# A change to a kernel

A Trainium2 kernel in Tile. Each change is traced through the code before it is run; then its result is given, and at the end why.

## The inputs

From the reference program:

~~~python
D_MODEL = 1024
BATCH = 1
SEQ = 512
DEPTH = 1
CHUNK = 64
D_POOL = D_MODEL // 2
POOL_WINDOWS = (2, 4, 8, 16)
POOL_GROUPS = len(POOL_WINDOWS)
POOL_GROUP_DIM = D_POOL // POOL_GROUPS
D_CONV = D_MODEL // 2
CONV_WIDTH = 3
D_IN = D_POOL + 3 * D_CONV + 2 * D_MODEL
N_KEYS = 128
N_EXPERTS = N_KEYS * N_KEYS
PEER_HEADS = 8
PEER_QUERY_DIM = 256
PEER_HALF = PEER_QUERY_DIM // 2
PEER_TOPK = 16
PEER_TOKEN_BLOCK = 128
RMS_EPS = 1e-6
kernel_name = "hybrid_pool_shortconv_peer_block"
_drawn_inputs = setup_inputs
def setup_inputs(seed: int = 0) -> dict:
    key = jax.random.key(seed)
    ks = jax.random.split(key, 16)
    f32 = jnp.float32
    nrm = lambda k, shape, s: jax.random.normal(k, shape, f32) * s
    L = DEPTH
    return {
        "x": nrm(ks[0], (BATCH, SEQ, D_MODEL), 1.0),
        "g_mix": 1.0 + nrm(ks[1], (L, D_MODEL), 0.02),
        "w_in": nrm(ks[2], (L, D_MODEL, D_IN), D_MODEL ** -0.5),
        "pool_group_w": nrm(ks[3], (L, POOL_GROUPS, POOL_GROUP_DIM, POOL_GROUP_DIM), POOL_GROUP_DIM ** -0.5),
        "pool_scale": 1.0 + nrm(ks[4], (L, D_POOL), 0.02),
        "conv_w": nrm(ks[5], (L, CONV_WIDTH, D_CONV), CONV_WIDTH ** -0.5),
        "w_branch_pool": nrm(ks[6], (L, D_POOL, D_MODEL), D_POOL ** -0.5),
        "w_branch_conv": nrm(ks[7], (L, D_CONV, D_MODEL), D_CONV ** -0.5),
        "w_out": nrm(ks[8], (L, D_MODEL, D_MODEL), D_MODEL ** -0.5),
        "g_ffn": 1.0 + nrm(ks[9], (L, D_MODEL), 0.02),
        "w_q": nrm(ks[10], (L, D_MODEL, PEER_HEADS * PEER_QUERY_DIM), D_MODEL ** -0.5),
        "sub_keys": nrm(ks[11], (L, PEER_HEADS, 2, N_KEYS, PEER_HALF), PEER_HALF ** -0.5),
        "expert_u": nrm(ks[12], (L, N_EXPERTS, D_MODEL), D_MODEL ** -0.5),
        "expert_v": nrm(ks[13], (L, N_EXPERTS, D_MODEL), PEER_HEADS ** -0.5),
        "g_final": 1.0 + nrm(ks[14], (D_MODEL,), 0.02),
    }
def setup_inputs(seed=0):
    import zlib
    import numpy as np
    out = dict(_drawn_inputs(seed))
    spreads = {}
    factors = {'pool_scale': 10.495, 'g_final': 23.853, 'g_ffn': 12.719}
    for name, (base, spread) in spreads.items():
        noise = np.random.default_rng([zlib.crc32(name.encode()), seed]).standard_normal(out[name].shape)
        drawn = base * np.exp(spread * noise) if base else spread * noise
        out[name] = __import__('jax').numpy.asarray(drawn.astype(out[name].dtype))
    for name, factor in factors.items():
        out[name] = (out[name] * factor).astype(out[name].dtype)
    return out
~~~

## The kernel

This version passes the check below.

~~~python
from contextlib import ExitStack
import concourse.bass as bass
import concourse.tile as tile
from concourse import mybir
from concourse._compat import with_exitstack
from concourse.masks import make_identity
F32 = mybir.dt.float32
F32R = mybir.dt.float32r
I32 = mybir.dt.int32
U32 = mybir.dt.uint32
AF = mybir.ActivationFunctionType
ALU = mybir.AluOpType
AX = mybir.AxisListType
P = 128
D = 1024
T = 512
NT = T // P
DC = D // P
H = 8
TOPK = 16
NK = 128
NC = 80
EPS = 1e-6
LOW = -3.0e38
KD = 3
TD = KD * P
U_NORM, U_HEAD, U_GATE, U_BUILD, U_END = 2, 1, 7, 6, 4
TG, IG = 32, 4
def f(ap):
    return ap.bitcast(F32)
@with_exitstack
def block_kernel(ctx: ExitStack, tc: tile.TileContext, io, out, dbg=None):
    nc = tc.nc
    dbg = dbg or {}
    def split(Hd, Ld, src, pool=False):
        nc.scalar.copy(Hd, src)
        (nc.gpsimd if pool else nc.vector).tensor_tensor(Ld, src, f(Hd), ALU.subtract)
    def mm3(o, lh, ll, rh, rl, first, last):
        nc.tensor.matmul(o, lh, rh, start=first, stop=False)
        nc.tensor.matmul(o, lh, rl, start=False, stop=False)
        nc.tensor.matmul(o, ll, rh, start=False, stop=last)
    psum = ctx.enter_context(tc.tile_pool(name="psum", bufs=1, space=bass.MemoryType.PSUM))
    def bank(i, dt=F32):
        return psum.tile([P, 512], dt, tag=f"b{i}", name=f"b{i}")
    ring = [0]
    def rbank(lo=0, hi=8):
        ring[0] += 1
        return bank(lo + ring[0] % (hi - lo))
    keep = ctx.enter_context(tc.tile_pool(name="keep", bufs=1))
    work = ctx.enter_context(tc.tile_pool(name="work", bufs=2))
    x1 = keep.tile([P, NT, D], F32, name="x1")
    for tb in range(NT):
        nc.sync.dma_start(x1[:, tb], io["x"][tb * P:(tb + 1) * P])
    gb = work.tile([P, D], F32, tag="gb", name="gb", bufs=1)
    nc.scalar.dma_start(gb, io["g_mix"][None, :].to_broadcast([P, D]))
    pscale = keep.tile([P, 4], F32, name="pscale")
    nc.scalar.dma_start(pscale, io["pool_scale"])
    cw = keep.tile([P, 12], F32, name="cw")
    nc.scalar.dma_start(cw, io["conv_w"])
    ident = keep.tile([P, P], F32, name="ident")
    make_identity(nc, ident)
    iota = keep.tile([P, P], F32, name="iota")
    nc.gpsimd.iota(iota, pattern=[[1, P]], base=0, channel_multiplier=0, allow_small_or_imprecise_dtypes=True)
    rcnt = keep.tile([P, 4, 16], F32, name="rcnt")
    for g, w in enumerate((2, 4, 8, 16)):
        nc.vector.tensor_scalar(rcnt[:, g], iota[:, :16], 1.0, float(w), op0=ALU.add, op1=ALU.min)
    nc.vector.reciprocal(rcnt, rcnt)
    rank0 = keep.tile([P, TOPK], F32, name="rank0")
    nc.vector.tensor_scalar(rank0, iota[:, :TOPK], 2.0, 1.0, op0=ALU.mult, op1=ALU.max)
    ones = keep.tile([P, NT * TOPK], U32, name="ones")
    nc.vector.memset(ones, 1)
    thirty = keep.tile([P, NT * TOPK], U32, name="thirty")
    nc.vector.memset(thirty, 30)
    def rms(x_tb, junk):
        st = work.tile([P, 4], F32, tag="rms", name="st", bufs=4)
        nc.scalar.activation(junk, x_tb, AF.Square, accum_out=st[:, 0:1])
        nc.vector.tensor_scalar(st[:, 1:2], st[:, 0:1], 1.0 / D, EPS, op0=ALU.mult, op1=ALU.add)
        nc.scalar.activation(st[:, 2:3], st[:, 1:2], AF.Sqrt)
        nc.vector.reciprocal(st[:, 2:3], st[:, 2:3])
        nc.vector.tensor_tensor(st[:, 3:4], st[:, 2:3], st[:, 2:3], ALU.mult)
        nc.vector.tensor_tensor(st[:, 3:4], st[:, 3:4], st[:, 1:2], ALU.mult)
        nc.vector.tensor_scalar(st[:, 3:4], st[:, 3:4], -0.5, 1.5, op0=ALU.mult, op1=ALU.add)
        nc.vector.tensor_tensor(st[:, 3:4], st[:, 3:4], st[:, 2:3], ALU.mult)
        return st[:, 3:4]
    def norm(tb, g, dst=None):
        xg = dst if dst is not None else work.tile([P, D], F32, tag="xg", name="xg", bufs=2)
        r = rms(x1[:, tb], xg)
        nc.vector.scalar_tensor_tensor(xg, x1[:, tb], r, g, op0=ALU.mult, op1=ALU.mult)
        return xg
    def norm_T(tb, xg, hH, hL, banks):
        ts = slice(tb * P, (tb + 1) * P)
        for q in range(2):
            b = banks[q] if banks else rbank()
            for c in range(4):
                nc.tensor.transpose(b[:, c * P:(c + 1) * P], xg[:, (4 * q + c) * P:(4 * q + c + 1) * P], ident)
            split(hH[:, 4 * q:4 * q + 4, ts], hL[:, 4 * q:4 * q + 4, ts], b.rearrange("p (c t) -> p c t", c=4))
    wpool = tc.alloc_tile_pool(name="wpool", bufs=2, side="right", reuse_waits="tile")
    fpool = tc.alloc_tile_pool(name="fpool", bufs=1, reuse_waits="tile")
    nw = [0]
    def load_w(src, n, m):
        raw = wpool.tile([P, n, m], F32, tag="raw", name="raw")
        wh = wpool.tile([P, n, m], F32R, tag="wh", name="wh")
        wl = wpool.tile([P, n, m], F32R, tag="wl", name="wl")
        nc.sync.dma_start(raw, src)
        nw[0] += 1
        split(wh, wl, raw, pool=nw[0] % 2 == 0)
        return wh, wl
    hH = keep.tile([P, DC, T], F32R, tag="hH", name="hH")
    hL = keep.tile([P, DC, T], F32R, tag="hL", name="hL")
    for tb in range(NT):
        norm_T(tb, norm(tb, gb), hH, hL, None)
    w_in = io["w_in"].rearrange("(k p) m -> p k m", p=P)
    def z_pair(col):
        return load_w(w_in[:, :, col:col + 256], DC, 256)
    def z_chunk(w, u):
        o = rbank()
        for k in range(DC):
            mm3(o, w[0][:, k, u * P:(u + 1) * P], w[1][:, k, u * P:(u + 1) * P], hH[:, k], hL[:, k], k == 0, k == DC - 1)
        return o
    pHL = fpool.tile([P, 2, 4, T], F32R, name="pHL")
    pH, pL = pHL[:, 0], pHL[:, 1]
    yH = fpool.tile([P, 4, T], F32R, name="yH")
    yL = fpool.tile([P, 4, T], F32R, name="yL")
    mH = fpool.tile([P, DC, T], F32R, name="mH")
    mL = fpool.tile([P, DC, T], F32R, name="mL")
    gw = wpool.tile([P, 4, P], F32, tag="raw", name="gw")
    nc.sync.dma_start(gw, io["pool_group_w"].rearrange("g c d -> c g d"))
    gwH = fpool.tile([P, 4, P], F32R, tag="sg", name="gwH", bufs=4)
    gwL = fpool.tile([P, 4, P], F32R, tag="sg", name="gwL", bufs=4)
    split(gwH, gwL, gw)
    for g, w in enumerate((2, 4, 8, 16)):
        if g % 2 == 0:
            wz = z_pair(g * P)
        z = z_chunk(wz, g % 2)
        u = fpool.tile([P, T], F32, tag="u", name="u", bufs=2)
        nc.scalar.copy(u, z)
        s = u
        step = 1
        while step < w:
            s2 = fpool.tile([P, T], F32, tag="s", name="s2", bufs=2)
            nc.vector.tensor_copy(s2[:, :step], s[:, :step])
            nc.vector.tensor_tensor(s2[:, step:], s[:, step:], s[:, :T - step], ALU.add)
            s, step = s2, step * 2
        p = fpool.tile([P, T], F32, tag="p", name="p", bufs=2)
        nc.vector.tensor_tensor(p[:, :16], s[:, :16], rcnt[:, g], ALU.mult)
        nc.vector.tensor_tensor(p[:, :16], p[:, :16], u[:, :16], ALU.subtract)
        nc.vector.scalar_tensor_tensor(p[:, 16:], s[:, 16:], 1.0 / w, u[:, 16:], op0=ALU.mult, op1=ALU.subtract)
        qH = fpool.tile([P, T], F32R, tag="sg", name="qH", bufs=4)
        qL = fpool.tile([P, T], F32R, tag="sg", name="qL", bufs=4)
        split(qH, qL, p)
        o = rbank()
        mm3(o, gwH[:, g], gwL[:, g], qH, qL, True, True)
        nc.scalar.activation(pH[:, g], o, AF.Copy, scale=pscale[:, g:g + 1])
        nc.vector.scalar_tensor_tensor(pL[:, g], o, pscale[:, g:g + 1], f(pH[:, g]), op0=ALU.mult, op1=ALU.subtract)
    for hf in range(2):
        wc = z_pair(512 + hf * 256)
        wv = z_pair(1536 + hf * 256)
        us = []
        for e in range(2):
            zc = z_chunk(wc, e)
            cs = fpool.tile([P, T], F32, tag="u", name="cs", bufs=2)
            nc.scalar.copy(cs, zc)
            us.append(cs)
        for e in range(2):
            zv = z_chunk(wv, e)
            up = fpool.tile([P, T + 2], F32, tag="up", name="up", bufs=2)
            nc.vector.memset(up[:, 0:2], 0.0)
            nc.vector.tensor_tensor(up[:, 2:], zv, us[e], ALU.mult)
            g = hf * 2 + e
            y = fpool.tile([P, T], F32, tag="s", name="y", bufs=2)
            nc.vector.tensor_scalar(y, up[:, 0:T], cw[:, g:g + 1], None, op0=ALU.mult)
            for k in (1, 2):
                nc.vector.scalar_tensor_tensor(y, up[:, k:k + T], cw[:, 4 * k + g:4 * k + g + 1], y, op0=ALU.mult, op1=ALU.add)
            us[e] = y
        wb = z_pair(1024 + hf * 256)
        for e in range(2):
            zb = z_chunk(wb, e)
            p = fpool.tile([P, T], F32, tag="p", name="yb", bufs=2)
            nc.vector.tensor_tensor(p, zb, us[e], ALU.mult)
            split(yH[:, hf * 2 + e], yL[:, hf * 2 + e], p)
    w_bp = io["w_branch_pool"].rearrange("(k p) m -> p k m", p=P)
    w_bc = io["w_branch_conv"].rearrange("(k p) m -> p k m", p=P)
    def branch(w, aH, aL, u):
        o = rbank()
        for k in range(4):
            mm3(o, w[0][:, k, u * P:(u + 1) * P], w[1][:, k, u * P:(u + 1) * P], aH[:, k], aL[:, k], k == 0, k == 3)
        return o
    for hf in range(4):
        sg = []
        for gate in range(2):
            w = z_pair(2048 + 1024 * gate + hf * 256)
            for e in range(2):
                z = z_chunk(w, e)
                s = fpool.tile([P, T], F32, tag="sg", name="sg", bufs=4)
                nc.scalar.activation(s, z, AF.Sigmoid)
                sg.append(s)
        wp_ = load_w(w_bp[:, :, hf * 256:(hf + 1) * 256], 4, 256)
        wc_ = load_w(w_bc[:, :, hf * 256:(hf + 1) * 256], 4, 256)
        for e in range(2):
            j = hf * 2 + e
            oa = branch(wp_, pH, pL, e)
            ob = branch(wc_, yH, yL, e)
            m = fpool.tile([P, T], F32, tag="p", name="m", bufs=2)
            t = fpool.tile([P, T], F32, tag="s", name="t", bufs=2)
            nc.vector.tensor_tensor(m, oa, sg[e], ALU.mult)
            nc.vector.tensor_tensor(t, ob, sg[2 + e], ALU.mult)
            nc.vector.tensor_tensor(m, m, t, ALU.add)
            split(mH[:, j], mL[:, j], m)
    w_o = io["w_out"].rearrange("(k p) m -> p k m", p=P)
    gb2 = work.tile([P, D], F32, tag="gb", name="gb2", bufs=1)
    nc.sync.dma_start(gb2, io["g_ffn"][None, :].to_broadcast([P, D]))
    hn = keep.tile([P, NT - KD, D], F32, name="hn")
    h2H = keep.tile([P, DC, T], F32R, tag="hH", name="h2H")
    h2L = keep.tile([P, DC, T], F32R, tag="hL", name="h2L")
    def w_out_block(wo, tb, cols):
        o = rbank()
        ts = slice(tb * P, (tb + 1) * P)
        for k in range(DC):
            w = wo[k // 4]
            mm3(o, mH[:, k, ts], mL[:, k, ts], w[0][:, k % 4], w[1][:, k % 4], k == 0, k == DC - 1)
        nc.vector.tensor_tensor(x1[:, tb, cols], o, x1[:, tb, cols], ALU.add)
    def load_wo(hf):
        cols = slice(hf * 512, (hf + 1) * 512)
        return [load_w(w_o[:, 4 * q:4 * q + 4, cols], 4, 512) for q in range(2)], cols
    wo, cols = load_wo(0)
    for tb in range(NT):
        w_out_block(wo, tb, cols)
    wo, cols = load_wo(1)
    xgs = []
    for tb in range(NT):
        w_out_block(wo, tb, cols)
        if tb >= 1:
            norm_T(tb - 1, xgs[tb - 1], h2H, h2L, None)
        xgs.append(norm(tb, gb2, hn[:, tb - KD] if tb >= KD else None))
    if "x1" in dbg:
        nc.sync.dma_start(dbg["x1"].rearrange("(n p) d -> p n d", p=P), x1)
    fpool.release()
    upool = tc.alloc_tile_pool(name="upool", bufs=2, reuse_waits="tile")
    qpool = tc.alloc_tile_pool(name="qpool", bufs=1, reuse_waits="tile")
    n_ahead = U_NORM + H * U_HEAD + U_GATE + (TD // 4 - 1) // U_BUILD + 1 + U_END
    dram = ctx.enter_context(tc.tile_pool(name="dram", bufs=1, space=bass.MemoryType.DRAM))
    Gd = dram.tile([TD // TG, P, NK, TG], F32, name="Gd")
    Ad = dram.tile([n_ahead, P, TD], F32, name="Ad")
    raws, us, hid = {}, {}, {}
    nu = [0]
    def u_load(i):
        if i < NK:
            raws[i] = upool.tile([P, DC, P], F32, tag="ur", name="ur", bufs=3)
            nc.sync.dma_start(raws[i], io["expert_ut"][i])
    def u_high(i):
        if i < NK:
            us[i] = [upool.tile([P, DC, P], F32R, tag=f"u{x}", name=f"u{x}", bufs=3) for x in "HL"]
            nc.scalar.copy(us[i][0], raws[i])
    def u_low(i, eng):
        if i < NK:
            eng.tensor_tensor(us[i][1], raws.pop(i), f(us[i][0]), ALU.subtract)
    def u_split(i, eng):
        u_high(i)
        u_low(i, eng)
    def u_mm(i):
        o = bank(i % 2)
        uH, uL = us.pop(i)
        for c in range(DC):
            mm3(o[:, :TD], uH[:, c], uL[:, c], h2H[:, c, :TD], h2L[:, c, :TD], c == 0, c == DC - 1)
        return o
    def u_act(i, o):
        a = upool.tile([P, TD], F32, tag="a", name="a", bufs=3)
        nc.scalar.activation(a, o[:, :TD], AF.Gelu)
        if i < n_ahead:
            nc.scalar.dma_start(Ad[i], a)
        else:
            hid[i] = a
    def u_tick(n=1, eng=nc.gpsimd):
        for _ in range(n):
            i = nu[0]
            nu[0] += 1
            u_load(i + 3)
            u_high(i + 2)
            if eng is not None:
                u_low(i + 2, eng)
            u_act(i, u_mm(i))
    ms = tc.manual_schedule()
    ms.__enter__()
    for i in range(3):
        u_load(i)
    for i in range(2):
        u_split(i, nc.vector)
    skT = qpool.tile([P, 2 * H, NK], F32, name="skT")
    nc.sync.dma_start(skT, io["sub_keys_t"])
    w_q = io["w_q"].rearrange("(k p) m -> p k m", p=P)
    tv = qpool.tile([P, NT, 2 * H, TOPK], F32, name="tv")
    ti = qpool.tile([P, NT, 2 * H, TOPK], U32, name="ti")
    fv = qpool.tile([P, NT, H, TOPK], F32, name="fv")
    fp = qpool.tile([P, NT, H, TOPK], U32, name="fp")
    key = [qpool.tile([P, NT, H, TOPK], F32, name=f"key{s}") for s in range(2)]
    def top16(vals, idx, src, scratch):
        lo, hi = slice(0, 8), slice(8, 16)
        for tb in order:
            nc.vector.max(vals[:, tb, lo], src[:, tb])
        for tb in order:
            nc.vector.max_index(idx[:, tb, lo], vals[:, tb, lo], src[:, tb])
        for tb in order:
            nc.vector.match_replace(scratch[:, tb], vals[:, tb, lo], src[:, tb], LOW)
        for tb in order:
            nc.vector.max(vals[:, tb, hi], scratch[:, tb])
        for tb in order:
            nc.vector.max_index(idx[:, tb, hi], vals[:, tb, hi], scratch[:, tb])
    order = [NT - 1 - i for i in range(NT)]
    cands = {}
    def load_q(h):
        raw = wpool.tile([P, DC, 256], F32, tag="raw", name="raw")
        wh = wpool.tile([P, DC, 256], F32R, tag="wh", name="wh")
        wl = wpool.tile([P, DC, 256], F32R, tag="wl", name="wl")
        nc.sync.dma_start(raw, w_q[:, :, h * 256:(h + 1) * 256])
        split(wh, wl, raw, pool=True)
        return wh, wl
    def queries(w, s):
        o = bank(2 + s)
        for k in range(DC):
            mm3(o, w[0][:, k, s * P:(s + 1) * P], w[1][:, k, s * P:(s + 1) * P], h2H[:, k], h2L[:, k], k == 0, k == DC - 1)
        q = qpool.tile([P, T], F32, tag="q", name="q", bufs=2)
        nc.scalar.copy(q, o)
        return q
    def best_keys(q, h, s):
        n = 2 * h + s
        o = bank(4 + s)
        for tb in range(NT):
            nc.tensor.matmul(o[:, tb * P:(tb + 1) * P], q[:, tb * P:(tb + 1) * P], skT[:, n], start=True, stop=True)
        sc = qpool.tile([P, NT, NK], F32, tag="sc", name="sc", bufs=2)
        nc.scalar.copy(sc, o.rearrange("p (n k) -> p n k", n=NT))
        sc2 = qpool.tile([P, NT, NK], F32, tag="sc2", name="sc2", bufs=1)
        top16(tv[:, :, n], ti[:, :, n], sc, sc2)
    def candidates(h):
        cand = qpool.tile([P, NT, NC], F32, tag="cand", name="cand", bufs=1)
        c0, a0, na, nb = 0, 0, 2, 16
        while a0 < TOPK:
            dst = cand[:, :, c0:c0 + na * nb].rearrange("p n (a b) -> p n a b", a=na)
            nc.gpsimd.tensor_tensor(dst, tv[:, :, 2 * h, a0:a0 + na][:, :, :, None].to_broadcast([P, NT, na, nb]),
                                    tv[:, :, 2 * h + 1, None, :nb].to_broadcast([P, NT, na, nb]), ALU.add)
            c0, a0 = c0 + na * nb, a0 + na
            na, nb = a0, nb // 2
        cands[h] = cand
    eqs = {}
    def best_pairs(h):
        cand = cands.pop(h)
        c2 = qpool.tile([P, NT, NC], F32, tag="c2", name="c2", bufs=1)
        top16(fv[:, :, h], fp[:, :, h], cand, c2)
        dk = [qpool.tile([P, NT, TOPK], U32, tag=f"dk{k}", name=f"dk{k}", bufs=1) for k in range(5)]
        t_, m_, q_, x_, b_ = dk
        p_ = fp[:, :, h]
        cst = lambda c: c.rearrange("p (n k) -> p n k", n=NT)
        af = qpool.tile([P, NT, TOPK], F32, tag="af", name="af", bufs=1)
        nc.vector.tensor_scalar(t_, p_, 4, None, op0=ALU.logical_shift_right)
        nc.vector.tensor_scalar(q_, p_, 15, None, op0=ALU.bitwise_and)
        nc.vector.tensor_scalar(m_, t_, 1, None, op0=ALU.max)
        nc.vector.tensor_tensor(b_, cst(thirty), m_, ALU.logical_shift_right)
        nc.vector.tensor_tensor(b_, q_, b_, ALU.bitwise_and)
        nc.vector.tensor_scalar(m_, m_, -1, 5, op0=ALU.mult, op1=ALU.add)
        nc.vector.tensor_tensor(x_, q_, m_, ALU.logical_shift_right)
        nc.vector.tensor_tensor(t_, cst(ones), t_, ALU.logical_shift_left)
        nc.vector.scalar_tensor_tensor(af, x_, 2.0, t_, op0=ALU.mult, op1=ALU.add)
        full = [P, NT, TOPK, TOPK]
        for s, (r, tab) in enumerate(((af, rank0), (b_, iota))):
            eq = qpool.tile(full, F32, tag=f"eq{s}", name="eq", bufs=1)
            nc.vector.tensor_tensor(eq, r[:, :, :, None].to_broadcast(full),
                                    tab[:, None, None, :TOPK].to_broadcast(full), ALU.is_equal)
            tf = qpool.tile([P, NT, TOPK], F32, tag="tf", name="tf", bufs=2)
            nc.vector.tensor_copy(tf, ti[:, :, 2 * h + s])
            eqs[h, s] = (eq, tf)
    def pair_mults(h):
        full = [P, NT, TOPK, TOPK]
        for s in range(2):
            eq, tf = eqs[h, s]
            nc.gpsimd.tensor_tensor(eq, eq, tf[:, :, None, :].to_broadcast(full), ALU.mult)
    def pair_keys(h):
        for s in range(2):
            nc.vector.tensor_reduce(key[s][:, :, h], eqs.pop((h, s))[0], AX.X, ALU.add)
    w = load_q(0)
    u_tick(U_NORM)
    norm_T(NT - 1, xgs[NT - 1], h2H, h2L, (bank(6), bank(7)))
    for h in range(H):
        q0 = queries(w, 0)
        if h > 0:
            best_keys(q1, h - 1, 1)
            candidates(h - 1)
        w_next = load_q(h + 1) if h + 1 < H else None
        q1 = queries(w, 1)
        best_keys(q0, h, 0)
        if h > 1:
            pair_keys(h - 2)
        if h > 0:
            best_pairs(h - 1)
        u_tick(U_HEAD)
        if h > 0:
            pair_mults(h - 1)
        w = w_next
    best_keys(q1, H - 1, 1)
    u_tick()
    candidates(H - 1)
    u_tick()
    pair_keys(H - 2)
    best_pairs(H - 1)
    u_tick(2)
    pair_mults(H - 1)
    u_tick(U_GATE - 4)
    gate = qpool.tile([P, NT, H, TOPK], F32, tag="sc2", name="gate", bufs=1)
    zs = qpool.tile([P, NT, H], F32, tag="dk0", name="zs", bufs=1)
    nc.vector.tensor_tensor(gate, fv, fv[:, :, :, 0:1].to_broadcast([P, NT, H, TOPK]), ALU.subtract)
    nc.scalar.activation(gate, gate, AF.Exp)
    nc.vector.tensor_reduce(zs, gate, AX.X, ALU.add)
    nc.vector.reciprocal(zs, zs)
    nc.vector.tensor_tensor(gate, gate, zs[:, :, :, None].to_broadcast([P, NT, H, TOPK]), ALU.mult)
    pair_keys(H - 1)
    cols = [upool.tile([P, KD, P], F32, name=f"col{s}", bufs=1) for s in range(3)]
    for s, src in enumerate((key[0], key[1], gate)):
        b = bank(2 + s)
        for tb in range(KD):
            nc.tensor.transpose(b[:, tb * P:(tb + 1) * P], src[:, tb].rearrange("p h k -> p (h k)"), ident)
        nc.scalar.copy(cols[s].rearrange("p n t -> p (n t)"), b[:, :TD])
    gidx = upool.tile([P, NT - KD, P], I32, name="gidx", bufs=1)
    ggate = upool.tile([P, NT - KD, P], F32, name="ggate", bufs=1)
    for tb in range(KD, NT):
        nc.vector.scalar_tensor_tensor(gidx[:, tb - KD], key[0][:, tb].rearrange("p h k -> p (h k)"), float(NK),
                                       key[1][:, tb].rearrange("p h k -> p (h k)"), op0=ALU.mult, op1=ALU.add)
        nc.vector.tensor_copy(ggate[:, tb - KD], gate[:, tb].rearrange("p h k -> p (h k)"))
    if "gate" in dbg:
        for nm, tl in (("gate", gate), ("key0", key[0]), ("key1", key[1])):
            nc.sync.dma_start(dbg[nm].rearrange("(n p) d -> p n d", p=P), tl.rearrange("p n h k -> p n (h k)"))
    wpool.release()
    qpool.release()
    opool = tc.alloc_tile_pool(name="opool", bufs=4, reuse_waits="tile")
    spool = tc.alloc_tile_pool(name="spool", bufs=3, side="right", reuse_waits="tile")
    for n in range(TD // 4):
        tb, t0 = divmod(4 * n, P)
        if n % U_BUILD == 0:
            u_tick(1, None)
        if 4 * n % TG == 0:
            stage = spool.tile([P, NK, TG], F32, tag="stage", name="stage")
        if n % U_BUILD == U_BUILD - 2:
            u_low(nu[0] + 1, nc.vector)
        b = bank(2 + n % 6)
        oi = opool.tile([P, 4, P], F32, tag="oi", name="oi")
        full = [P, 4, P]
        nc.vector.tensor_tensor(oi, iota[:, None, :].to_broadcast(full),
                                cols[0][:, tb, t0:t0 + 4][:, :, None].to_broadcast(full), ALU.is_equal)
        oj = opool.tile([P, 4, P], F32, tag="oj", name="oj")
        nc.vector.tensor_tensor(oj, iota[:, None, :].to_broadcast(full),
                                cols[1][:, tb, t0:t0 + 4][:, :, None].to_broadcast(full), ALU.is_equal)
        nc.gpsimd.tensor_tensor(oj, oj, cols[2][:, tb, t0:t0 + 4][:, :, None].to_broadcast(full), ALU.mult)
        for t in range(4):
            nc.tensor.matmul(b[:, t * P:(t + 1) * P], oj[:, t], oi[:, t], start=True, stop=True)
        t1 = 4 * n % TG
        nc.scalar.copy(stage[:, :, t1:t1 + 4], b.rearrange("p (t i) -> p i t", t=4))
        if t1 + 4 == TG:
            nc.sync.dma_start(Gd[4 * n // TG], stage)
    opool.release()
    spool.release()
    vpool = tc.alloc_tile_pool(name="vpool", bufs=2, reuse_waits="tile")
    vraw, vs, gts, ws, abs_ = {}, {}, {}, {}, {}
    def v_load(i):
        if i < NK:
            vraw[i] = vpool.tile([P, D], F32, tag="vr", name="vr", bufs=3)
            nc.sync.dma_start(vraw[i], io["expert_v"][i * P:(i + 1) * P])
    def g_load(i):
        if i < NK:
            if i % IG == 0:
                gt = vpool.tile([P, TD // TG, IG, TG], F32, tag="gt", name="gt")
                nc.sync.dma_start(gt.rearrange("p n i t -> p n (i t)"),
                                  Gd[:, :, i:i + IG, :].rearrange("n j i t -> j n (i t)"))
                for k in range(IG):
                    gts[i + k] = gt[:, :, k]
            if i < n_ahead:
                abs_[i] = vpool.tile([P, TD], F32, tag="ab", name="ab", bufs=3)
                nc.sync.dma_start(abs_[i], Ad[i])
    def v_split(i, pool):
        if i < NK:
            vH = vpool.tile([P, D], F32R, tag="vH", name="vH", bufs=3)
            vL = vpool.tile([P, D], F32R, tag="vL", name="vL", bufs=3)
            split(vH, vL, vraw.pop(i), pool=pool)
            vs[i] = (vH, vL)
    def weigh(i):
        if i < NK:
            a = abs_.pop(i) if i < n_ahead else hid.pop(i)
            nc.vector.tensor_tensor(a.rearrange("p (n t) -> p n t", t=TG), a.rearrange("p (n t) -> p n t", t=TG), gts.pop(i), ALU.mult)
            wH = vpool.tile([P, TD], F32R, tag="wH", name="wH")
            wL = vpool.tile([P, TD], F32R, tag="wL", name="wL")
            split(wH, wL, a)
            ws[i] = (wH, wL)
    def v_mm(i):
        wH, wL = ws.pop(i)
        vH, vL = vs.pop(i)
        for tb in range(KD):
            ts = slice(tb * P, (tb + 1) * P)
            for lw, rw, last in ((wH, vH, False), (wH, vL, False), (wL, vH, True)):
                for hf in range(2):
                    nc.tensor.matmul(acc[tb][hf], lw[:, ts], rw[:, hf * 512:(hf + 1) * 512],
                                     start=i == 0 and rw is vH and lw is wH, stop=last and i == NK - 1)
    dots = upool.tile([P, NT - KD, P], F32, name="dots", bufs=1)
    CH, LAG, GB = 16, 4, 6
    plan = []
    for g in range(NT - KD):
        for c in range(P // CH + 1):
            if c < P // CH:
                plan += [("u", g, k) for k in range(c * CH, (c + 1) * CH)]
            if c:
                plan += [("v", g, k) for k in range((c - 1) * CH, c * CH)]
    rows = {}
    n_issue, n_done = [0], [0]
    def gather_issue(upto):
        while n_issue[0] < min(upto, len(plan)):
            kind, g, k = plan[n_issue[0]]
            r = vpool.tile([P, D], F32, tag="gr", name="gr", bufs=GB)
            nc.gpsimd.indirect_dma_start(out=r, out_offset=None, in_=io["expert_u" if kind == "u" else "expert_v"],
                                         in_offset=bass.IndirectOffsetOnAxis(ap=gidx[:, g, k:k + 1], axis=0))
            rows[n_issue[0]] = r
            n_issue[0] += 1
    def gather_use(upto):
        while n_done[0] < min(upto, len(plan)):
            n = n_done[0]
            kind, g, k = plan[n]
            r = rows.pop(n)
            if kind == "u":
                nc.vector.tensor_tensor_reduce(out=r, in0=r, in1=hn[:, g], op0=ALU.mult, op1=ALU.add, scale=1.0,
                                               scalar=0.0, accum_out=dots[:, g, k:k + 1])
                if k % CH == CH - 1:
                    cs = slice(k - CH + 1, k + 1)
                    nc.scalar.activation(dots[:, g, cs], dots[:, g, cs], AF.Gelu)
                    nc.gpsimd.tensor_tensor(dots[:, g, cs], dots[:, g, cs], ggate[:, g, cs], ALU.mult)
            else:
                nc.vector.scalar_tensor_tensor(x1[:, KD + g], r, dots[:, g, k:k + 1], x1[:, KD + g], op0=ALU.mult, op1=ALU.add)
            n_done[0] += 1
    gfin = vpool.tile([P, D], F32, name="gfin", bufs=1)
    def finish(tb):
        yo = vpool.tile([P, D], F32, tag="gr", name="yo", bufs=GB)
        r = rms(x1[:, tb], yo)
        nc.vector.scalar_tensor_tensor(yo, x1[:, tb], r, gfin, op0=ALU.mult, op1=ALU.mult)
        nc.sync.dma_start(out[tb * P:(tb + 1) * P], yo)
    acc = [[bank(2 + 2 * tb + hf) for hf in range(2)] for tb in range(KD)]
    for i in range(3):
        v_load(i)
    for i in range(2):
        v_split(i, True)
    gather_issue(LAG)
    g_load(0)
    g_load(1)
    u_tick(U_END)
    assert nu[0] == n_ahead
    weigh(0)
    nc.sync.dma_start(gfin, io["g_final"][None, :].to_broadcast([P, D]))
    units = n_ahead * 0.25 + (NK - n_ahead) - 4
    spent = 0.0
    for i in range(NK):
        v_load(i + 3)
        g_load(i + 2)
        both = i + 1 >= n_ahead and i + 1 < NK
        spent += 1 if both else 0.25
        want = int(len(plan) * spent / units)
        v_split(i + 2, both or i % 2 == 0)
        if both:
            u_load(i + 4)
            u_split(i + 3, nc.vector)
            o = u_mm(i + 1)
            u_act(i + 1, o)
        v_mm(i)
        weigh(i + 1)
        gather_use(want)
        gather_issue(want + LAG)
    gather_use(len(plan))
    for tb in range(KD, NT):
        finish(tb)
    for tb in range(KD):
        for hf in range(2):
            nc.vector.tensor_tensor(x1[:, tb, hf * 512:(hf + 1) * 512], acc[tb][hf], x1[:, tb, hf * 512:(hf + 1) * 512], ALU.add)
        finish(tb)
    ms.__exit__(None, None, None)
    vpool.release()
    upool.release()
_SHAPES = {
    "x": (T, D), "g_mix": (D,), "w_in": (D, 4096), "pool_group_w": (4, P, P), "pool_scale": (P, 4), "conv_w": (P, 12),
    "w_branch_pool": (512, D), "w_branch_conv": (512, D), "w_out": (D, D), "g_ffn": (D,), "w_q": (D, 2048),
    "sub_keys_t": (P, 2 * H, NK), "expert_u": (NK * NK, D), "expert_ut": (NK, P, DC, P), "expert_v": (NK * NK, D),
    "g_final": (D,),
}
def _layout(inputs):
    import numpy as _np
    a = {n: _np.asarray(v) for n, v in inputs.items()}
    a["pool_scale"] = a["pool_scale"].reshape(4, P).T
    a["conv_w"] = a["conv_w"].reshape(12, P).T
    a["sub_keys_t"] = a.pop("sub_keys").reshape(2 * H, NK, P).transpose(2, 0, 1)
    a["expert_ut"] = a["expert_u"].reshape(NK, P, DC, P).transpose(0, 3, 2, 1)
    return {n: _np.ascontiguousarray(a[n]).reshape(s) for n, s in _SHAPES.items()}
def kernel(**inputs):
    import concourse.bacc as _bacc
    from concourse.bass_utils import run_bass_kernel_spmd as _run
    nc = _bacc.Bacc("TRN2", target_bir_lowering=False, num_devices=1)
    arrays, io = {}, {}
    for name, a in _layout(inputs).items():
        arrays[f"in_{name}"] = a
        io[name] = nc.dram_tensor(f"in_{name}", a.shape, F32, kind="ExternalInput").ap()
    out = nc.dram_tensor("out_dram", (T, D), F32, kind="ExternalOutput").ap()
    with tile.TileContext(nc) as tc:
        block_kernel(tc, io, out)
    r = _run(nc, [arrays], core_ids=[0])
    return r.results[0]["out_dram"].reshape(1, T, D)
~~~

## The check

Each version is built for the chip and then run in the instruction-level simulator with its race detector on. The run must end, and the outputs must be finite and agree with the reference within bounds. A version can fail by a data race, a semaphore race, a deadlock, NaN or inf, wrong values, a read of memory that it has not written, or a refusal by the build. The simulator fills memory that was never written with NaN and refuses most reads of bytes that still belong to an earlier tile. Tile gives a tile its slot at its first write; tiles of one tag take their slots in the order in which the code first writes them, while other ready work may be reordered; a deadlock over slots is found when the kernel is built.

## Change 1, to the kernel above

~~~diff
--- before.py
+++ after.py
@@ -24,7 +24,7 @@
 LOW = -3.0e38
 KD = 3
 TD = KD * P
-U_NORM, U_HEAD, U_GATE, U_BUILD, U_END = 2, 1, 7, 6, 4
+U_NORM, U_HEAD, U_GATE, U_BUILD, U_END = 2, (1, 1, 2, 1, 2, 1, 2, 1), 6, 6, 4
 TG, IG = 32, 4
 def f(ap):
     return ap.bitcast(F32)
@@ -48,10 +48,12 @@
         return bank(lo + ring[0] % (hi - lo))
     keep = ctx.enter_context(tc.tile_pool(name="keep", bufs=1))
     work = ctx.enter_context(tc.tile_pool(name="work", bufs=2))
+    wpool = tc.alloc_tile_pool(name="wpool", bufs=2, side="right", reuse_waits="tile")
+    fpool = tc.alloc_tile_pool(name="fpool", bufs=1, reuse_waits="tile")
     x1 = keep.tile([P, NT, D], F32, name="x1")
     for tb in range(NT):
         nc.sync.dma_start(x1[:, tb], io["x"][tb * P:(tb + 1) * P])
-    gb = work.tile([P, D], F32, tag="gb", name="gb", bufs=1)
+    gb = fpool.tile([P, D], F32, tag="gb", name="gb")
     nc.scalar.dma_start(gb, io["g_mix"][None, :].to_broadcast([P, D]))
     pscale = keep.tile([P, 4], F32, name="pscale")
     nc.scalar.dma_start(pscale, io["pool_scale"])
@@ -83,7 +85,7 @@
         nc.vector.tensor_tensor(st[:, 3:4], st[:, 3:4], st[:, 2:3], ALU.mult)
         return st[:, 3:4]
     def norm(tb, g, dst=None):
-        xg = dst if dst is not None else work.tile([P, D], F32, tag="xg", name="xg", bufs=2)
+        xg = dst if dst is not None else fpool.tile([P, D], F32, tag="xg", name="xg", bufs=2)
         r = rms(x1[:, tb], xg)
         nc.vector.scalar_tensor_tensor(xg, x1[:, tb], r, g, op0=ALU.mult, op1=ALU.mult)
         return xg
@@ -94,8 +96,6 @@
             for c in range(4):
                 nc.tensor.transpose(b[:, c * P:(c + 1) * P], xg[:, (4 * q + c) * P:(4 * q + c + 1) * P], ident)
             split(hH[:, 4 * q:4 * q + 4, ts], hL[:, 4 * q:4 * q + 4, ts], b.rearrange("p (c t) -> p c t", c=4))
-    wpool = tc.alloc_tile_pool(name="wpool", bufs=2, side="right", reuse_waits="tile")
-    fpool = tc.alloc_tile_pool(name="fpool", bufs=1, reuse_waits="tile")
     nw = [0]
     def load_w(src, n, m):
         raw = wpool.tile([P, n, m], F32, tag="raw", name="raw")
@@ -207,7 +207,7 @@
             nc.vector.tensor_tensor(m, m, t, ALU.add)
             split(mH[:, j], mL[:, j], m)
     w_o = io["w_out"].rearrange("(k p) m -> p k m", p=P)
-    gb2 = work.tile([P, D], F32, tag="gb", name="gb2", bufs=1)
+    gb2 = fpool.tile([P, D], F32, tag="gb", name="gb2")
     nc.sync.dma_start(gb2, io["g_ffn"][None, :].to_broadcast([P, D]))
     hn = keep.tile([P, NT - KD, D], F32, name="hn")
     h2H = keep.tile([P, DC, T], F32R, tag="hH", name="h2H")
@@ -237,7 +237,7 @@
     fpool.release()
     upool = tc.alloc_tile_pool(name="upool", bufs=2, reuse_waits="tile")
     qpool = tc.alloc_tile_pool(name="qpool", bufs=1, reuse_waits="tile")
-    n_ahead = U_NORM + H * U_HEAD + U_GATE + (TD // 4 - 1) // U_BUILD + 1 + U_END
+    n_ahead = U_NORM + sum(U_HEAD) + U_GATE + (TD // 4 - 1) // U_BUILD + 1 + U_END
     dram = ctx.enter_context(tc.tile_pool(name="dram", bufs=1, space=bass.MemoryType.DRAM))
     Gd = dram.tile([TD // TG, P, NK, TG], F32, name="Gd")
     Ad = dram.tile([n_ahead, P, TD], F32, name="Ad")
@@ -390,27 +390,28 @@
             pair_keys(h - 2)
         if h > 0:
             best_pairs(h - 1)
-        u_tick(U_HEAD)
-        if h > 0:
+        u_tick(U_HEAD[h])
+        if 0 < h < H - 1:
             pair_mults(h - 1)
         w = w_next
     best_keys(q1, H - 1, 1)
-    u_tick()
+    u_tick(2)
+    pair_mults(H - 2)
     candidates(H - 1)
     u_tick()
-    pair_keys(H - 2)
     best_pairs(H - 1)
-    u_tick(2)
-    pair_mults(H - 1)
-    u_tick(U_GATE - 4)
     gate = qpool.tile([P, NT, H, TOPK], F32, tag="sc2", name="gate", bufs=1)
     zs = qpool.tile([P, NT, H], F32, tag="dk0", name="zs", bufs=1)
     nc.vector.tensor_tensor(gate, fv, fv[:, :, :, 0:1].to_broadcast([P, NT, H, TOPK]), ALU.subtract)
+    pair_keys(H - 2)
+    pair_mults(H - 1)
+    u_tick()
     nc.scalar.activation(gate, gate, AF.Exp)
     nc.vector.tensor_reduce(zs, gate, AX.X, ALU.add)
     nc.vector.reciprocal(zs, zs)
     nc.vector.tensor_tensor(gate, gate, zs[:, :, :, None].to_broadcast([P, NT, H, TOPK]), ALU.mult)
     pair_keys(H - 1)
+    u_tick(U_GATE - 4)
     cols = [upool.tile([P, KD, P], F32, name=f"col{s}", bufs=1) for s in range(3)]
     for s, src in enumerate((key[0], key[1], gate)):
         b = bank(2 + s)
@@ -428,8 +429,20 @@
             nc.sync.dma_start(dbg[nm].rearrange("(n p) d -> p n d", p=P), tl.rearrange("p n h k -> p n (h k)"))
     wpool.release()
     qpool.release()
+    vpool = tc.alloc_tile_pool(name="vpool", bufs=3, reuse_waits="tile")
     opool = tc.alloc_tile_pool(name="opool", bufs=4, reuse_waits="tile")
     spool = tc.alloc_tile_pool(name="spool", bufs=3, side="right", reuse_waits="tile")
+    vraw, vs, gts, ws, abs_ = {}, {}, {}, {}, {}
+    def v_load(i):
+        if i < NK:
+            vraw[i] = vpool.tile([P, D], F32, tag="vr", name="vr", bufs=3)
+            nc.sync.dma_start(vraw[i], io["expert_v"][i * P:(i + 1) * P])
+    def v_split(i, pool):
+        if i < NK:
+            vH = vpool.tile([P, D], F32R, tag="vH", name="vH", bufs=3)
+            vL = vpool.tile([P, D], F32R, tag="vL", name="vL", bufs=3)
+            split(vH, vL, vraw.pop(i), pool=pool)
+            vs[i] = (vH, vL)
     for n in range(TD // 4):
         tb, t0 = divmod(4 * n, P)
         if n % U_BUILD == 0:
@@ -438,6 +451,10 @@
             stage = spool.tile([P, NK, TG], F32, tag="stage", name="stage")
         if n % U_BUILD == U_BUILD - 2:
             u_low(nu[0] + 1, nc.vector)
+        if TD // 4 - 12 <= n < TD // 4 - 9:
+            v_load(n - (TD // 4 - 12))
+        if n in (TD // 4 - 6, TD // 4 - 3):
+            v_split((n - (TD // 4 - 6)) // 3, True)
         b = bank(2 + n % 6)
         oi = opool.tile([P, 4, P], F32, tag="oi", name="oi")
         full = [P, 4, P]
@@ -452,38 +469,27 @@
         t1 = 4 * n % TG
         nc.scalar.copy(stage[:, :, t1:t1 + 4], b.rearrange("p (t i) -> p i t", t=4))
         if t1 + 4 == TG:
-            nc.sync.dma_start(Gd[4 * n // TG], stage)
+            nc.scalar.dma_start(Gd[4 * n // TG], stage)
     opool.release()
     spool.release()
-    vpool = tc.alloc_tile_pool(name="vpool", bufs=2, reuse_waits="tile")
-    vraw, vs, gts, ws, abs_ = {}, {}, {}, {}, {}
-    def v_load(i):
-        if i < NK:
-            vraw[i] = vpool.tile([P, D], F32, tag="vr", name="vr", bufs=3)
-            nc.sync.dma_start(vraw[i], io["expert_v"][i * P:(i + 1) * P])
+    epool = tc.alloc_tile_pool(name="epool", bufs=2, reuse_waits="tile")
     def g_load(i):
         if i < NK:
             if i % IG == 0:
-                gt = vpool.tile([P, TD // TG, IG, TG], F32, tag="gt", name="gt")
+                gt = epool.tile([P, TD // TG, IG, TG], F32, tag="gt", name="gt")
                 nc.sync.dma_start(gt.rearrange("p n i t -> p n (i t)"),
                                   Gd[:, :, i:i + IG, :].rearrange("n j i t -> j n (i t)"))
                 for k in range(IG):
                     gts[i + k] = gt[:, :, k]
             if i < n_ahead:
-                abs_[i] = vpool.tile([P, TD], F32, tag="ab", name="ab", bufs=3)
+                abs_[i] = epool.tile([P, TD], F32, tag="ab", name="ab", bufs=3)
                 nc.sync.dma_start(abs_[i], Ad[i])
-    def v_split(i, pool):
-        if i < NK:
-            vH = vpool.tile([P, D], F32R, tag="vH", name="vH", bufs=3)
-            vL = vpool.tile([P, D], F32R, tag="vL", name="vL", bufs=3)
-            split(vH, vL, vraw.pop(i), pool=pool)
-            vs[i] = (vH, vL)
     def weigh(i):
         if i < NK:
             a = abs_.pop(i) if i < n_ahead else hid.pop(i)
             nc.vector.tensor_tensor(a.rearrange("p (n t) -> p n t", t=TG), a.rearrange("p (n t) -> p n t", t=TG), gts.pop(i), ALU.mult)
-            wH = vpool.tile([P, TD], F32R, tag="wH", name="wH")
-            wL = vpool.tile([P, TD], F32R, tag="wL", name="wL")
+            wH = epool.tile([P, TD], F32R, tag="wH", name="wH")
+            wL = epool.tile([P, TD], F32R, tag="wL", name="wL")
             split(wH, wL, a)
             ws[i] = (wH, wL)
     def v_mm(i):
@@ -509,7 +515,7 @@
     def gather_issue(upto):
         while n_issue[0] < min(upto, len(plan)):
             kind, g, k = plan[n_issue[0]]
-            r = vpool.tile([P, D], F32, tag="gr", name="gr", bufs=GB)
+            r = epool.tile([P, D], F32, tag="gr", name="gr", bufs=GB)
             nc.gpsimd.indirect_dma_start(out=r, out_offset=None, in_=io["expert_u" if kind == "u" else "expert_v"],
                                          in_offset=bass.IndirectOffsetOnAxis(ap=gidx[:, g, k:k + 1], axis=0))
             rows[n_issue[0]] = r
@@ -529,21 +535,17 @@
             else:
                 nc.vector.scalar_tensor_tensor(x1[:, KD + g], r, dots[:, g, k:k + 1], x1[:, KD + g], op0=ALU.mult, op1=ALU.add)
             n_done[0] += 1
-    gfin = vpool.tile([P, D], F32, name="gfin", bufs=1)
+    gfin = epool.tile([P, D], F32, name="gfin", bufs=1)
     def finish(tb):
-        yo = vpool.tile([P, D], F32, tag="gr", name="yo", bufs=GB)
+        yo = epool.tile([P, D], F32, tag="gr", name="yo", bufs=GB)
         r = rms(x1[:, tb], yo)
         nc.vector.scalar_tensor_tensor(yo, x1[:, tb], r, gfin, op0=ALU.mult, op1=ALU.mult)
         nc.sync.dma_start(out[tb * P:(tb + 1) * P], yo)
     acc = [[bank(2 + 2 * tb + hf) for hf in range(2)] for tb in range(KD)]
-    for i in range(3):
-        v_load(i)
-    for i in range(2):
-        v_split(i, True)
     gather_issue(LAG)
     g_load(0)
     g_load(1)
-    u_tick(U_END)
+    u_tick(U_END, nc.vector)
     assert nu[0] == n_ahead
     weigh(0)
     nc.sync.dma_start(gfin, io["g_final"][None, :].to_broadcast([P, D]))
@@ -573,6 +575,7 @@
             nc.vector.tensor_tensor(x1[:, tb, hf * 512:(hf + 1) * 512], acc[tb][hf], x1[:, tb, hf * 512:(hf + 1) * 512], ALU.add)
         finish(tb)
     ms.__exit__(None, None, None)
+    epool.release()
     vpool.release()
     upool.release()
 _SHAPES = {
~~~

### Trace

1. The hunks, in order.
 - `U_HEAD` becomes a tuple of eight counts; `U_GATE` goes from 7 to 6.
 - `wpool` and `fpool` are opened earlier; `gb`, `gb2` and `xg` move from `work` to `fpool`.
 - `n_ahead` uses `sum(U_HEAD)`, which resizes `Ad`.
 - The head loop uses `U_HEAD[h]` and skips `pair_mults` at h = 7. The tail moves `pair_mults(H - 2)`, `pair_keys(H - 2)`, `pair_mults(H - 1)` and the ticks, touching tags `eq0`, `eq1`, `tf`, `sc2` and `dk0`.
 - `vpool` opens before `opool`; three `v_load` and two `v_split` calls enter the build loop.
 - The `Gd` store goes from the sync queue to the scalar queue.
 - `gt`, `ab`, `wH`, `wL`, `gr` and `gfin` move to a new `epool`. The end ticks take `nc.vector`.

2. Tick counts. The tuple sums to 1+1+2+1+2+1+2+1 = 11. `n_ahead` = 2 + 11 + 6 + (95 // 6 = 15) + 1 + 4 = 39. Issued: 2 at the start, 11 in the heads, 2+1+1+2 = 6 in the tail, 16 in the build (n = 0, 6, ..., 90), and 4 at the end. That is 39, so `assert nu[0] == n_ahead` holds. `Ad[38]` is the last one stored and the last one loaded. At i = 38 the main loop calls `u_load(42)`, `u_split(41)` and `u_mm(39)`. The last tick (38) had loaded 41 and split 40, so each index has a writer.

3. Does `fpool.release()` now free an `xg` that is still read? After the release, the only such read is `norm_T(NT - 1, xgs[NT - 1], ...)`. For tb = 3, `norm(tb, gb2, hn[:, tb - KD] if tb >= KD else None)` gives `hn`, which lives in `keep`. `xgs[0..2]` are transposed in the loop before the release, at tb = 1, 2 and 3. `gb2` is last read there too. The two `xg` slots suffice: `xgs[0]` is consumed before tile 2 is first written. The move closes clean.

4. Space in bytes per partition. `keep` is 16384 + 32768 + 4096 plus 1920 of small tiles, about 55200.
 - First phase: `wpool` takes 49152. `fpool` takes 65536 + 8192 + 4096 + 4096 + 4096 + 4112 + 4096 + 8192, about 102400. With the `rms` tiles the sum is about 206900, against about 212992 usable under the Trainium skill's SBUF page. The moved tiles cost what they cost in `work`.
 - Build phase: `upool` about 47616, `vpool` 36864, `opool` 16384, `spool` 49152. With `keep` this is about 205200.
 - Main phase: `epool` about 51700 in place of the last two, so less. All fit.

5. Tail order, traced by tag. In `best_pairs(h)` the line `eq = qpool.tile(full, F32, tag=f"eq{s}", name="eq", bufs=1)` gives one slot for each s, first written by the Vector `is_equal`. Its readers are `pair_mults(h)` on GpSimd and then `pair_keys(h)`, a Vector `tensor_reduce`.
 - h = 1: `best_pairs(0)` writes eq, and `pair_mults(0)` multiplies it.
 - h = 2: `pair_keys(0)` precedes `best_pairs(1)`; the slot is free.
 - h = 7: `pair_keys(5)`, then `best_pairs(6)`; `pair_mults(6)` is skipped.
 After the loop come `u_tick(2)`, `pair_mults(6)`, `candidates(7)`, `u_tick()` and `best_pairs(7)`. Only then come the gate subtraction and `pair_keys(6)`.

6. Does anything release head 6's eq before head 7 first writes eq? `eqs[6, 0]` and `eqs[7, 0]` are separate dictionary entries, but both tiles carry tag `eq0` with one slot; `eq1` is alike. Head 6's tile still has its reader `eqs.pop((6, s))[0]` in `pair_keys(H - 2)`, now placed after `best_pairs(H - 1)`. Head 7's `is_equal` must wait for that `tensor_reduce`. Both are Vector instructions, and this stretch lies inside `ms = tc.manual_schedule()`, which runs from the first `u_load` to the end. Taken as written order, the reduce stands behind the write that waits for it.

7. Could the reduce be hoisted instead? It depends only on `pair_mults(6)`, so a scheduler free to reorder could run it first. The internals of `manual_schedule` are not printed; its name and the hand-interleaved code point to written order. The skill's PSUM page gives ScalarE, VectorE and GpSimdE queues as strict FIFO, so the Vector queue itself cannot step past the waiting `is_equal`. `tf` has two slots and is no obstacle: head 6 and head 7 take one each. The cycle rests on the single eq slots.

8. Remaining tail tiles. `gate` takes `sc2` after the last `top16` scratch, and `zs` takes `dk0` after head 7's final read of `t_`. The subtraction reads `fv` once all heads are written. None of these adds another cycle.

9. Early V work. `v_load` runs at n = 84, 85 and 86 for indices 0, 1 and 2. `v_split` runs at n = 90 and 93 for 0 and 1. The main loop continues with `v_load(3)`, into the slot freed by the split of 0, and `v_split(2)`. Three slots hold. The Pool half of the split touches SBUF only, so it is legal there. `vpool` takes the region `qpool` held, under tile waits.

10. The `Gd` store on the scalar queue and its later sync read touch one DRAM tile, and the dependency tracking puts a completion wait between them. `epool` replaces the released `opool`, and the closing order `epool`, `vpool`, `upool` is a stack. `u_tick(U_END, nc.vector)` is a legal SBUF subtraction.

11. Weighing: counts, space, moved pools and DRAM order hold. The one fault is head 7's eq write, which needs the single slot whose last reader follows it on the same in-order engine. If written order is kept it occurs on every run and is found at build time, before any values exist. The forecast is a deadlock over slots; the residual doubt is only whether the builder may hoist the reduction.

Verdict before the run: it deadlocks (chance of passing: 9 in 100).

### Result

The version deadlocked.

~~~text
DeadlockException: Deadlock detected!
Tile ur_3941 (needed by I-3942, InstDMACopy from kernel.py::249) is waiting for a slot of tag 'ur' (without tag= or offset=, a tile's tag is its name) of pool 'upool' (bufs=3); all of that tag's slots are held by ur_3782, ur_3867, ur_3907.
Tile eq_3852 (needed by I-3853, InstTensorTensor from kernel.py::365) is waiting for a slot of tag 'eq0' of pool 'qpool' (bufs=1); all of that tag's slots are held by eq_3637.
If the tiles on a line above must be live at the same time, raise bufs= for their tag or give some of them another tag.
  line 604, in kernel: with tile.TileContext(nc) as tc:
~~~

## Trying a fix

Step 6 found it: `eq_3852` is head 7's tile, and the one `eq0` slot is held by `eq_3637`, head 6's. The `ur` line likely follows: `pair_mults(H - 1)` waits for head 7's `eq`, blocking later Pool `u_low` calls. `pair_keys(H - 2)` must precede `best_pairs(H - 1)`.

~~~diff
--- before.py
+++ after.py
@@ -400,9 +400,9 @@
     candidates(H - 1)
     u_tick()
+    pair_keys(H - 2)
     best_pairs(H - 1)
     gate = qpool.tile([P, NT, H, TOPK], F32, tag="sc2", name="gate", bufs=1)
     zs = qpool.tile([P, NT, H], F32, tag="dk0", name="zs", bufs=1)
     nc.vector.tensor_tensor(gate, fv, fv[:, :, :, 0:1].to_broadcast([P, NT, H, TOPK]), ALU.subtract)
-    pair_keys(H - 2)
     pair_mults(H - 1)
     u_tick()
~~~

With the reduction first, head 6's `eq0` and `eq1` tiles have their last reader ahead of head 7's `is_equal`. `pair_mults(H - 2)` already stands earlier on Pool and frees both `tf` slots, so no new cycle forms. No byte or tick count changes. The remaining risk is a fault the deadlock hid, in the early V loads or in `epool` over old regions; the totals of about 205200 bytes and 39 ticks make that unlikely. Chance of passing: 90 in 100.

The patched version passed the check.

The run confirms that this order builds and gives right values; the patched version was not run on a chip. It cures the fault and gives up the placing of `pair_keys(H - 2)` behind `best_pairs(H - 1)` and the gate subtraction. "`pair_keys(H - 2)` must precede" holds only while each `eq` tag has one slot. The message does not number the heads. That `eq_3637` is head 6's and `eq_3852` head 7's follows from the order of the calls, in which only head 6's `pair_keys` stands behind the next head's `is_equal`, and the patch, which moves that call alone, bears it out.

## Why change 1 failed

A tile's first write waits for a slot of its tag, and the slot comes free only after the holder's last use, here by a reader; the message states that wait. Under a manual schedule without `engines=`, which keeps the written order on every engine, a reader written later on the same engine cannot end it. Before the change, `pair_keys(H - 2)` stood ahead of `best_pairs(H - 1)`, so one slot for each s sufficed.

On a chip. The build stops while the instructions are being ordered, so no program exists and nothing reaches a chip.

The trace in hindsight. The forecast of a deadlock was right. Step 6 decided it, and step 5 supplied the single slot and the order of calls. Step 7 says that head 6 and head 7 take one `tf` slot each, which is false but without bearing on the verdict. The line with `tag="tf", name="tf", bufs=2` runs once for each s under one tag, so a head takes both slots. `tf` is no obstacle because `pair_mults(6)`, the last reader of head 6's `tf` tiles, stands before `best_pairs(7)`. Step 7 also rested partly on a guess about `manual_schedule`; the result shows that the reduce was not hoisted out of the cycle. The trace did not foresee the `ur` line. The patched version keeps the rest of the change, and its run agrees with the closings on tick counts, space and the moved pools in steps 2, 3, 4 and 9, though it tested none of these hunks alone.

To carry over. When a change under a manual schedule moves the last reader of a tile behind the first write of a later tile of the same tag on the same engine, count the tiles of that tag live at once against its `bufs`.
